# A change to a kernel

A Trainium2 kernel in Tile for eight cores. Each change is traced through the code before it is run; then its result is given, and at the end why.

## The inputs

From the reference program:

~~~python
D_MODEL = 1024
BATCH = 1
SEQ = 512
DEPTH = 2
GRID_W = 64
CTX_LEN = 256
CHUNK = 128
A_GROUPS = 4
A_W = D_MODEL // 2
A_GROUP_DIM = A_W // A_GROUPS
B_HEAD_DIM = 64
B_W = D_MODEL // 2
B_HEADS = B_W // B_HEAD_DIM
WIN_H = 8
WIN_W = 16
MIX_IN = 2 * A_W + 3 * B_W
MIX_OUT = A_W + B_W
CONV_K = 31
CONV_W = D_MODEL
FFN = 4 * D_MODEL
N_EVEN = (DEPTH + 1) // 2
N_ODD = DEPTH // 2
EPS = 1e-6
NEG = -1e30
kernel_name = "hybrid_gmlp_natten_conformer_dit"
_drawn_inputs = setup_float32
def setup_float32(seed: int = 0) -> dict:
    key = jax.random.key(0)
    ks = jax.random.split(key, 24)
    f32 = jnp.float32
    nrm = lambda k, shape, s: jax.random.normal(k, shape, f32) * s
    D = D_MODEL
    return {
        "x": nrm(ks[0], (BATCH, SEQ, D), 1.0),
        "c": nrm(ks[1], (BATCH, D), 1.0),
        "ctx": nrm(ks[2], (BATCH, CTX_LEN, D), 1.0),
        "c_ctx": nrm(ks[3], (D,), 1.0),
        "w_mod": nrm(ks[4], (DEPTH, D, 6 * D), 0.5 * D ** -0.5),
        "b_mod": nrm(ks[5], (DEPTH, 6 * D), 0.02),
        "norm_g": 1.0 + nrm(ks[6], (DEPTH, 2, D), 0.05),
        "w_in": nrm(ks[7], (N_EVEN, D, MIX_IN), D ** -0.5),
        "w_out": nrm(ks[8], (N_EVEN, MIX_OUT, D), MIX_OUT ** -0.5),
        "ln_v_g": 1.0 + nrm(ks[9], (N_EVEN, A_W), 0.05),
        "w_sp": nrm(ks[10], (N_EVEN, A_GROUPS, CHUNK, CHUNK), CHUNK ** -0.5),
        "b_sp": 1.0 + nrm(ks[11], (N_EVEN, A_GROUPS, CHUNK), 0.1),
        "rpb": nrm(ks[12], (N_EVEN, B_HEADS, 2 * WIN_H - 1, 2 * WIN_W - 1), 0.1),
        "w_pw1": nrm(ks[13], (N_ODD, D, 2 * CONV_W), D ** -0.5),
        "b_pw1": nrm(ks[14], (N_ODD, 2 * CONV_W), 0.02),
        "w_dw": nrm(ks[15], (N_ODD, CONV_K, CONV_W), CONV_K ** -0.5),
        "b_dw": nrm(ks[16], (N_ODD, CONV_W), 0.02),
        "ln_c_g": 1.0 + nrm(ks[17], (N_ODD, CONV_W), 0.05),
        "ln_c_b": nrm(ks[18], (N_ODD, CONV_W), 0.02),
        "w_pw2": nrm(ks[19], (N_ODD, CONV_W, D), CONV_W ** -0.5),
        "b_pw2": nrm(ks[20], (N_ODD, D), 0.02),
        "w_ff1": nrm(ks[21], (DEPTH, D, FFN), D ** -0.5),
        "w_ff2": nrm(ks[22], (DEPTH, FFN, D), FFN ** -0.5),
        "final_g": 1.0 + nrm(ks[23], (D,), 0.05),
    }
def setup_float32(seed=0):
    import zlib
    import numpy as np
    out = dict(_drawn_inputs(seed))
    spreads = {}
    factors = {'ctx': 129.424,
     'ln_v_g': 7.194,
     'b_sp': 3.472,
     'rpb': 52.464,
     'b_pw1': 8.0,
     'b_dw': 8.0,
     'ln_c_g': 6.062,
     'ln_c_b': 28.23,
     'b_pw2': 8.0,
     'c_ctx': 8.0}
    for name, (base, spread) in spreads.items():
        noise = np.random.default_rng([zlib.crc32(name.encode()), seed]).standard_normal(out[name].shape)
        drawn = base * np.exp(spread * noise) if base else spread * noise
        out[name] = __import__('jax').numpy.asarray(drawn.astype(out[name].dtype))
    for name, factor in factors.items():
        out[name] = (out[name] * factor).astype(out[name].dtype)
    return out
def setup_inputs():
    return {k: jnp.asarray(v).astype(jnp.bfloat16) for k, v in setup_float32(0).items()}
~~~

## The kernel

This version passes the check below. Parts that the changes do not touch are left out, as marked.

~~~python
import numpy as np
import ml_dtypes
import concourse.tile as tile
from concourse import bass, mybir
F32 = mybir.dt.float32
BF = mybir.dt.bfloat16
ACT = mybir.ActivationFunctionType
OP = mybir.AluOpType
AX = mybir.AxisListType
ALL = ("core_a", "core_b", "hbm")
PAIR = ("core_a", "core_b")
EPS = 1e-6
NEG = -1e30
def input_shard_spec():
    return {
        "x": (None, ALL, None),
        "c": (None, ALL),
        "ctx": (None, ALL, None),
        "c_ctx": (ALL,),
        "w_mod": (None, ALL, None),
        "ln_v_g": (None, ALL),
        "w_sp": (None, PAIR, None, None),
# ... lines 23 to 53 left out
def kernel(tc: tile.TileContext, ins: dict, outs: list) -> None:
# ... lines 55 to 58 left out
    with ExitStack() as es:
# ... lines 60 to 63 left out
        E = mybir.EngineType
        es.enter_context(tc.manual_schedule(engines={E.Activation, E.PE, E.DVE, E.Pool, E.SP}))
        sync, act, dve, pe, pool = nc.sync, nc.scalar, nc.vector, nc.tensor, nc.gpsimd
        LNEXP, TANH, GELU = "natural_log_exp_and_others", "exp_and_others", "gelu_apprx_tanh_and_others"
        def table(name):
            act.preload_act_table_set(name)
        def T(shape, dt, name, tag=None):
            return wp.tile(shape, dt, name=name, tag=tag or name, bufs=1)
        def R(shape, dt, name, bufs):
            return wp.tile(shape, dt, name=name, tag=name, bufs=bufs)
        def acc(name):
            return ps.tile([128, 512], F32, name=name, tag="acc", bufs=4)
        def sml(name):
            return ps.tile([128, 512], F32, name=name, tag="sml", bufs=2)
        def tps(name, dt=F32):
            return ps.tile([128, 512 if dt == F32 else 1024], dt, name=name, tag="tps", bufs=2)
        def warm(n):
            p = sml("warm")
            for i in range(n):
                pe.matmul(p[:, 0:256], ident, cst[:, 192:448], start=True, stop=True)
        def gate(load, after):
            tc.add_manual_dep(
                load.ins, after.ins.name,
                mybir.DependencyInfo(mybir.DependencyClass.Sync, mybir.DependencyReason.DATA),
                reason="load window",
            )
# ... lines 90 to 98 left out
        FS = (slice(0, 5), slice(5, 8))
# ... lines 100 to 123 left out
        act.dma_start(out=cT[:, 1:2], in_=ins["c_ctx"][:].unsqueeze(1))
        pool.dma_start(out=cT[:, 0:1], in_=ins["c"][0].unsqueeze(1))
        sync.dma_start(out=xrow[0:64, :], in_=ins["x"][0])
        pool.dma_start(out=xrow[64:96, :], in_=ins["ctx"][0])
        table(LNEXP)
        sync.dma_start(out=wm[0][:, 1024:2048], in_=ins["w_mod"][0, :, 1024:2048])
        pool.dma_start(out=cst[:, 0:448], in_=consts_d[:, 0:448])
        cc = es.enter_context(
            tc.collective(
# ... lines 133 to 135 left out
        sems = iter(cc.sems)
        pool.dma_start(out=rpb[:], in_=ins["rpb"][0, 0])
        pool.dma_start(out=stW[:], in_=ins["w_dw"][0])
        sync.dma_start(out=stA[0:96, :], in_=ins["b_mod"][:, :].rearrange("l (t f) -> (l t) f", f=128))
        sync.dma_start(out=stA[96:128, :], in_=ins["norm_g"][:, :, :].rearrange("l s (t f) -> (l s t) f", f=128))
# ... lines 141 to 143 left out
        def load_wi(j):
            base = (pid * 64, pid * 64 + 1024, pid * 64 + 2048, pid * 64 + 1536, pid * 64 + 512, pidx * 64 + 512)[j]
            return sync.dma_start(out=wi[:, :, j, :], in_=win[:, :, bass.ds(base, 64)])
# ... lines 147 to 170 left out
        def exchange(dst, src, pattern, kind):
            sem = next(sems)
            inc = cc.remote_dma_broadcast_einops(dst, src, remote_sem=sem, **{kind: pattern})
            cc.wait_inc(sem, inc, acquire=[dst])
        def gather(dst, src):
            n = len(src.shape) - 1
            f = " ".join("abc"[:n])
            exchange(dst, src, f"R p {f} -> S p R {f}", "repeat")
        def scatter(dst, src):
            n = len(src.shape) - 2
            f = " ".join("abc"[:n])
            exchange(dst, src, f"R p S {f} -> S p R {f}", "rearrange")
        def rsqrt(dst, src, tmp):
            act.activation(tmp, src, ACT.Ln, bias=epsb[0 : tmp.shape[0], :])
            return act.activation(dst, tmp, ACT.Exp, scale=-0.5)
        def bc_t(v, n=32):
            return v.unsqueeze(1).to_broadcast([128, 8, n])
        def bc_f(v, n=32):
            return v.unsqueeze(2).to_broadcast([128, 8, n])
# ... lines 190 to 195 left out
        dve.tensor_tensor(sc[:], cr[:], cT[:], OP.mult)
        def mod_mm(l, t0, n, p):
            cols = 1 if t0 or l else 2
            for j in range(n):
                t = t0 + j
                pe.matmul(
                    p[:, cols * j : cols * j + cols], wm[l][:, t * 128 : (t + 1) * 128], sc[:, 0:cols], start=True, stop=True
                )
# ... lines 204 to 206 left out
        vA_t = ps.tile([128, 1024], BF, name="vA_t", tag="acc", bufs=4)
# ... lines 208 to 220 left out
        def tb_half(j):
            p = sml("tb_ps")
            tb_p.append(p)
            for i in range(24):
                o = 24 * j + i
                pe.matmul(p[0:16, i * 15 : i * 15 + 15], oh[0:31, 47 - o : 63 - o], rpbT[:], start=True, stop=True)
# ... lines 227 to 231 left out
        gather(r_e0[:], e0[:].rearrange("p n c -> p (n c)"))
        pool.dma_start(out=cst[:, 448:1216], in_=consts_d[:, 448:1216])
        vA = T([128, 128], F32, "vA")
        dve.tensor_copy(vA[:], vA_t[:, 0:128])
# ... lines 236 to 257 left out
        def vec(l, s):
            return mv[:, l * 48 + s * 8 : l * 48 + s * 8 + 8]
        def gain(name, scale, l, s):
            a = T([128, 8], F32, name)
            o = 96 + l * 16 + s * 8
            dve.scalar_tensor_tensor(a[:], scale, 1.0, vA[:, o : o + 8], OP.add, OP.mult)
            return a
        def affine(k, dst, src, scale, shift):
            if k % 4 == 2:
                return act.activation(dst, src, ACT.Identity, bias=shift[:, k : k + 1], scale=scale[:, k : k + 1])
            else:
                eng = pool if k == 7 else dve
                return eng.tensor_scalar(dst, src, scale[:, k : k + 1], shift[:, k : k + 1], OP.mult, OP.add)
        m0 = T([128, 32], F32, "m0")
# ... lines 272 to 295 left out
        def taps(a, b):
            for j in range(a, b):
                pool.tensor_scalar(diag[:, j, :], ident, wdh[:, j : j + 1], None, OP.mult)
        taps(0, 1)
        gather(r_hc[:], hc[:])
# ... lines 301 to 323 left out
        def proj_in(dst, s, kh):
            for k in range(4 * kh, 4 * kh + 4):
                m = pe.matmul(
                    dst[:], wi[:, k, s : s + 2, :].rearrange("p a b -> p (a b)"), r_hx[kh][:, k - 4 * kh, :, :],
                    start=(k == 0), stop=(k == 7),
                )
            return m
# ... lines 331 to 335 left out
        def load_wo(q):
            for h in range(2):
                src = ins["w_out"][0, h * 512 + q * 256 : h * 512 + (q + 1) * 256, :].rearrange("(r p) f -> p r f", p=64)
                sync.dma_start(out=wo[h * 64 : (h + 1) * 64, 4 * q : 4 * q + 4, :], in_=src)
# ... lines 340 to 395 left out
        for n in range(4):
            pool.tensor_scalar(
                gn[:, n, :], gg[:, n, :], gmv[:, n, 0:1], gr[:, n : n + 1], OP.subtract, OP.mult
            )
# ... lines 400 to 415 left out
        def top(b):
            nm = R([128, 1], F32, "nm", 4)
            dve.tensor_reduce(nm[:], s_ps[b][:], AX.X, OP.max, negate=True)
            p = R([128, 512], BF, "pt", 3)
            rs = R([128, 1], F32, "rsum", 4)
            act.activation(p[:], s_ps[b][:], ACT.Exp, bias=nm[:], accum_out=rs[:])
            pt.append(p)
            rsum.append(rs)
        def normed(b):
            ri = R([128, 1], F32, "rinv", 4)
            last = dve.reciprocal(ri[:], rsum[b][:])
            d = R([128, 128], BF, "dinv", 2)
            dve.tensor_scalar(d[:], ident, ri[:], None, OP.mult)
            pn.append(d)
            return last
        def flip(b):
            t = tps("pT_ps")
            for j in range(4):
                pe.matmul(
                    t[:, j * 128 : j * 128 + 128], pt[b][:, j * 128 : j * 128 + 128], pn[b][:], start=True, stop=True
                )
            pT = R([128, 4, 128], BF, "pT", 2)
            if b:
                act.copy(pT[:].rearrange("p j t -> p (j t)"), t[:])
            else:
                dve.tensor_copy(pT[:].rearrange("p j t -> p (j t)"), t[:])
            pTs.append(pT)
        def values(b):
            kcs = (0, 8, 24, 32)[b]
            vs = [starts.index(kcs), starts.index(kcs + 16), 7, 8]
            o = sml("o_ps")
            for j in range(4):
                pe.matmul(o[:, 0:128], vt[:, vs[j], :], pTs[b][:, j, :], start=(j == 0), stop=(j == 3))
            os_.append(o)
        def mixed(b):
            return dve.tensor_copy(
                mixT[b // 2][64:128, :, 16 * (b % 2) : 16 * (b % 2) + 16],
                os_[b][64:128, 0:128].rearrange("p (r c) -> p r c", c=16),
            )
# ... lines 455 to 469 left out
        def load_f1_0(q):
            return sync.dma_start(out=wf1[0][:, 2 * q : 2 * q + 2, :], in_=f1s[0][:, 2 * q : 2 * q + 2, :])
# ... lines 472 to 478 left out
        for j in range(9):
            src = vfa[:, j, :] if j < 4 else vfb[:, j - 4, :] if j < 7 else vfc[:, j - 7, :]
            pe.transpose(vv[:, j, :], src, ident[0:64, 0:64])
        sp_ps = sml("sp_ps")
# ... lines 483 to 489 left out
        def gated(i):
            h = slice(32 * i, 32 * i + 32)
            sb = T([64, 4, 2, 32], F32, f"sb{i}")
            pool.tensor_tensor(sb[:], sgr[:, :, :, h], bsr[:, :, :, h], OP.add)
            pool.tensor_tensor(
                mixT[i][0:64, :, :].rearrange("p (n a) c -> p n a c", a=2), sb[:], ur[:, :, :, h], OP.mult
            )
# ... lines 497 to 522 left out
        def fold_in(l, s, g, w, nm, name, to=None):
# ... lines 524 to 527 left out
            def shifted():
                p = sml("fold_ps")
                for m in range(nm):
                    for k in range(8):
                        pe.matmul(
                            p[:, 32 * m : 32 * m + 32], w[:, k, m * 128 : m * 128 + 128],
                            sh[:, k : k + 1].to_broadcast([128, 32]),
                            start=(k == 0), stop=(k == 7),
                        )
                return p
            def bias(p, eng):
                src = p[:, 0 : 32 * nm].rearrange("p (m t) -> p m t", t=32)[:, :, 0]
                eng.copy(b[:], src) if eng is act else eng.tensor_copy(b[:], src)
            wo_ = w if to is None else to
            def scale(k, eng):
                if eng is act:
                    act.activation(wo_[:, k, :], w[:, k, :], ACT.Copy, scale=a[:, k : k + 1])
                else:
                    eng.tensor_scalar(wo_[:, k, :], w[:, k, :], a[:, k : k + 1], None, OP.mult)
            return b, shifted, bias, scale
        bf = [None, None]
        def project(w, src, name, half=None, n=4):
            ps2 = [tps(f"{name}a"), tps(f"{name}b")]
            for f in range(8):
                for k in range(8):
                    pe.matmul(
                        ps2[f >= n][:, (f - n * (f >= n)) * 32 : (f - n * (f >= n)) * 32 + 32], w[:, k, f * 128 : f * 128 + 128],
                        src[:, k, :], start=(k == 0), stop=(k == 7),
                    )
                if f == n - 1 and half:
                    half(ps2)
            return ps2
        def send_tokens(i, pay):
            gather(r_x[i][:], pay[:])
            sq = R([128, 8, 32], BF, "sq", 2)
            act.activation(sq[:], pay[:], ACT.Square)
            return sq
        def send_scales(i, sq):
            p = sml("st_ps")
            for k in range(8):
                pe.matmul(p[:, 0:32], onesm[:], sq[:, k, :], start=(k == 0), stop=(k == 7))
            rt = R([128, 32], F32, "rt", 2)
            rr = R([128, 32], F32, "rr", 2)
            last = rsqrt(rr[:], p[:, 0:32], rt[:])
            gather(r_r[i][:], rr[:])
            return last
        parts = []
        def residual(i, g, x, xo):
            pay = R([128, 8, 32], BF, "pay", 2)
            tmp = R([128, 8, 32], F32, "tmp", 2)
            sq = R([128, 8, 32], BF, "sq", 2)
            def half(h, banks):
                n = 4 if i else 3
                f = slice(n, 8) if h else slice(0, n)
                n = f.stop - f.start
                dve.tensor_tensor(
                    tmp[:, f, :], banks[h][:, 0 : 32 * n].rearrange("p (f t) -> p f t", t=32),
                    g[:, f].unsqueeze(2).to_broadcast([128, n, 32]), OP.mult,
                )
                last = dve.tensor_tensor(pay[:, f, :], tmp[:, f, :], x[:, f, :], OP.add)
                gather((r_xh if i else r_xq)[h][:], pay[:, f, :])
                act.activation(sq[:, f, :], pay[:, f, :], ACT.Square)
                if h:
                    pool.tensor_tensor(xo[:], tmp[:], x[:], OP.add)
                return last
            parts.append(pay)
            return half, sq
        def x_in(i, k):
            n = 4 if i else 3
            return (r_xh if i else r_xq)[k >= n][:, :, k - n * (k >= n), :]
        def load_f1(q):
            return sync.dma_start(out=wf1[1][:, 4 * q : 4 * q + 4, :], in_=f1s[1][:, 4 * q : 4 * q + 4, :])
# ... lines 600 to 613 left out
        def y1_half(banks):
            scale(5, dve)
            scale(4, act)
            half1(0, banks)
            scale(6, dve)
# ... lines 619 to 623 left out
        def ffn(l, pre, mid, after0, after1, lead=None):
            last = None
            hid = [T([128, 4, 256], BF, f"hid{l}{i}", f"hid{i}") for i in range(2)]
            for i in range(2):
                rv = r_r[i][:].rearrange("p r t -> p (r t)")
                early = []
                def mm(p, m, k0, k1):
                    for k in range(k0, k1):
                        pe.matmul(
                            p[:, 0:256], wf1s[l][:, k, m * 128 : m * 128 + 128],
                            x_in(i, k),
                            start=(k == 0), stop=(k == 7),
                        )
                if lead and i == 0:
                    for m in range(4):
                        early.append(acc("ff1_ps"))
                        mm(early[m], m, 0, 3)
                    mm(early[0], 0, 3, 8)
                    mm(early[1], 1, 3, 8)
                    lead()
                for m in range(4):
                    p = early[m] if early else acc("ff1_ps")
                    if not early or m > 1:
                        mm(p, m, 3 if early else 0, 8)
                    t = R([128, 256], F32, "ft", 3)
                    dve.tensor_tensor(t[:], p[:, 0:256], rv, OP.mult)
                    rl = R([128, 256], BF, "rl", 3)
                    act.activation(rl[:], t[:], ACT.Relu, bias=bf[l][:, m : m + 1])
                    if last is not None:
                        dve.tensor_tensor(last[0], last[1][:], last[1][:], OP.mult)
                    last = (hid[i][:, m, :], rl)
                    pre(4 * i + m)
            dve.tensor_tensor(last[0], last[1][:], last[1][:], OP.mult)
            g = vec(l, 5)
            snd = [
                [T([128, 8, n, 32], BF, f"snd{l}{i}{q}", f"snd{i}{q}") for q, n in enumerate((5, 3))] for i in range(2)
            ]
            def ff2(i, f):
                p = acc("ff2_ps")
                for m in range(4):
                    pe.matmul(
                        p[:, 0:256], wf2[l][:, m, f * 128 : f * 128 + 128], hid[i][:, m, :],
                        start=(m == 0), stop=(m == 3),
                    )
                pv = p[:, 0:256].rearrange("p (r t) -> p r t", t=32)
                dst = snd[i][f // 5][:, :, f % 5, :]
                if f == 7 or (f % 2 and not (l and i)):
                    ev = dve.tensor_scalar(dst, pv, g[:, f : f + 1], None, OP.mult)
                else:
                    ev = act.activation(dst, pv, ACT.Copy, scale=g[:, f : f + 1])
                mid(i, f, ev)
            def summed():
                p = tps("rs_ps")
                for q, n in enumerate((160, 96)):
                    for r in range(8):
                        pe.matmul(
                            p[:, 160 * q : 160 * q + n], ident, r_rs[q][:, r].rearrange("p f t -> p (f t)"),
                            start=(r == 0), stop=(r == 7),
                        )
                return p[:, 0:256].rearrange("p (f t) -> p f t", t=32)
            def summed_q(q):
                p = tps("rs_ps")
                n = (160, 96)[q]
                own = [parts[-1], xlo] if l else []
                for j, t in enumerate(own):
                    pe.matmul(p[:, 0:n], ident, t[:, FS[q], :].rearrange("p f t -> p (f t)"), start=(j == 0), stop=False)
                for r in range(8):
                    pe.matmul(
                        p[:, 0:n], ident, r_rq[q][:, r].rearrange("p f t -> p (f t)"),
                        start=(r == 0 and not own), stop=(r == 7),
                    )
                return p[:, 0:n].rearrange("p (f t) -> p f t", t=32)
            for i in range(2):
                for f in range(8):
                    ff2(i, f)
                    if i and f == 2 and after0:
                        after0(summed())
                    if f in (4, 7):
                        scatter((r_rs, r_rq)[i][f // 5][:], snd[i][f // 5][:])
            return after1(summed, summed_q)
        wf1[1] = T([128, 8, 512], BF, "wf1_1", "wm0")
        gB = T([128, 8], F32, "gB")
        gH = T([128, 8], F32, "gH")
        bgt = T([128, 1], F32, "bgt")
        bat = T([128, 1], F32, "bat")
        e2 = T([128, 48, 1], F32, "e2")
        wp1s = T([128, 8, 2, 128], BF, "wp1s", "wi")
        wp2 = T([128, 8, 1024], BF, "wp2", "wo")
        p2 = ins["w_pw2"][0].rearrange("(k p) n -> p k n", p=128)
        def load_p2(q):
            return sync.dma_start(out=wp2[:, 2 * q : 2 * q + 2, :], in_=p2[:, 2 * q : 2 * q + 2, :])
        p1 = ins["w_pw1"][0].rearrange("(k p) (s n) -> p k s n", p=128, s=2)
        def load_p1(t):
            return sync.dma_start(out=wp1[:, :, t, :], in_=p1[:, :, t, bass.ds(pid * 128, 128)])
        gate(load_p1(0), x1_sent)
        def loads0(first):
            gate(sync.dma_start(out=wf2[0][:], in_=f2s[0]), first)
            load_wm(0, 2)
            load_p1(1)
        def load_wm(a, b):
            return sync.dma_start(out=wm[1][:, 1536 * a : 1536 * b], in_=ins["w_mod"][1, :, 1536 * a : 1536 * b])
        def pre0(j):
            if j == 0:
                loads0(send_scales(1, sq1))
                taps(14, 29)
            if j == 4:
                vb_ps = tps("vb_ps", BF)
                pe.transpose(vb_ps[:, 0:35], stB[:], ident[0:35, 0:35])
                dve.tensor_copy(vB[:], vb_ps[:, 0:35])
                pool.tensor_copy(vBh[:], vB[:, 8:24].unsqueeze(2).to_broadcast([128, 16, 32]))
        def mod_prod(h):
            p = sml("e2_ps")
            mod_mm(1, 24 * h, 24, p)
            return p
        def gather_e2(h, p):
            cp = dve.tensor_copy(e2[:, 24 * h : 24 * h + 24, :], p[:, 0:24].unsqueeze(2))
            gather((r_e2a, r_e2b)[h][:], e2[:, 24 * h : 24 * h + 24, :].rearrange("p a b -> p (a b)"))
            if h == 0:
                gate(load_wm(2, 3), cp)
            return cp
        def mod_half(h, r):
            m2 = R([128, 24], F32, "m2", 2)
            dve.tensor_reduce(m2[:], r[:].rearrange("p r f -> p f r"), AX.X, OP.add)
            o = 48 + 24 * h
            dve.tensor_tensor(mv[:, o : o + 24], m2[:], vA[:, o : o + 24], OP.add)
        fold1 = []
        def mid0(i, f, ev):
            if i == 0:
                if f == 2:
                    gather_e2(0, mod_prod(0))
                if f == 6:
                    mod_half(0, r_e2a)
                    fold1.extend(fold_in(1, 0, 0, wp1[:].rearrange("p k s n -> p k (s n)"), 2, "p1", wp1s[:].rearrange("p k s n -> p k (s n)")))
                if f == 7:
                    gate(load_wm(3, 4), ev)
                return
            if f == 5:
                send_scales(0, sA[1])
            for k in {1: (0, 1), 2: (5,), 3: (2, 6), 4: (3, 7), 5: (4,)}.get(f, ()):
                fold1[3](k, act if k > 4 else dve)
        def mod_f1():
            mod_half(1, r_e2b)
            fold1.extend(fold_in(1, 3, 1, wf1[1], 4, "f1", wf1s[1]))
            bf[1] = fold1[4]
            pool.tensor_tensor(gB[:], vec(1, 2), vB[:, 24:32], OP.mult)
            pool.tensor_scalar(gH[:], vec(1, 2), 0.5, None, OP.mult)
            for i in range(2):
                pool.tensor_tensor(xb[i][:], x2[i][:], bc_f(gB[:]), OP.add)
        sA = []
        def after0_0(p):
            pay = R([128, 8, 32], BF, "pay", 2)
            dve.tensor_tensor(pay[:], p, x1[0][:], OP.add)
            sA.extend([p, send_tokens(0, pay)])
            dve.tensor_tensor(x2[0][:], p, x1[0][:], OP.add)
        def after1_0(summed, summed_q):
            pay = R([128, 8, 32], BF, "pay", 2)
            sq1 = R([128, 8, 32], BF, "sq", 2)
            pa = [pw1(0, 1)]
            ps2 = []
            def add(f, q):
                o = 5 * q
                dve.tensor_tensor(pay[:, f, :], ps2[q][:, f.start - o : f.stop - o, :], x1[1][:, f, :], OP.add)
            def send(h):
                f = slice(4 * h, 4 * h + 4)
                gather(r_xh[h][:], pay[:, f, :])
                act.activation(sq1[:, f, :], pay[:, f, :], ACT.Square)
            ps2.append(summed_q(0))
            add(slice(0, 4), 0)
            send(0)
            add(slice(4, 5), 0)
            pa.append(pw1(0, 0, None, 0, 2))
            ps2.append(summed_q(1))
            add(slice(5, 8), 1)
            send(1)
            pw1(0, 0, pa[1], 2, 8)
            last = send_scales(1, sq1)
            fold1[2](fold1[1](), dve)
            bp = fold1[0]
            pool.tensor_tensor(bat[:], bp[:, 0:1], vB[:, 33:34], OP.add)
            pool.tensor_tensor(bgt[:], bp[:, 1:2], vB[:, 34:35], OP.add)
            pool.tensor_scalar(bgt[:], bgt[:], 0.5, None, OP.mult)
            for q in range(2):
                f = FS[q]
                dve.tensor_tensor(x2[1][:, f, :], ps2[q], x1[1][:, f, :], OP.add)
            gate(load_f1(0), last)
            load_f1(1)
            return pa
        def pw1(i, s, p=None, k0=0, k1=8):
            p = acc("pw1_ps") if p is None else p
            for k in range(k0, k1):
                src = x_in(1, k) if i else r_x[0][:, :, k, :]
                pe.matmul(p[:, 0:256], wp1s[:, k, s, :], src, start=(k == 0), stop=(k == 7))
            return p
        pa0 = ffn(0, pre0, mid0, after0_0, after1_0)
        yv = ypad[:, 15:527].rearrange("p (r c) -> p r c", c=64)
        def glu(i, pw, mid=None):
            rv = r_r[i][:].rearrange("p r t -> p (r t)")
            t = R([128, 256], F32, "ft", 3)
            dve.tensor_tensor(t[:], pw[0][:, 0:256], rv, OP.mult)
            th = R([128, 256], F32, "glu", 2)
            act.activation(th[:], t[:], ACT.Tanh, bias=bgt[:], scale=0.5)
            if mid:
                mid()
            t = R([128, 256], F32, "ft", 3)
            dve.tensor_tensor(t[:], pw[1][:, 0:256], rv, OP.mult)
            return th, t
        def glu_one(th):
            th1 = R([128, 8, 32], BF, "glua", 2)
            dve.tensor_scalar(th1[:].rearrange("p r t -> p (r t)"), th[:], 1.0, None, OP.add)
            return th1
        def glu_out(i, th1, t):
            dve.scalar_tensor_tensor(
                yv[:, :, 32 * i : 32 * i + 32], t[:].rearrange("p (r t) -> p r t", t=32), bat[:], th1[:], OP.add, OP.mult
            )
        table(TANH)
        th, t0 = glu(0, pa0)
        pa1 = [acc("pw1_ps"), acc("pw1_ps")]
        for kh in range(2):
            for s in (1, 0):
                pw1(1, s, pa1[1 - s], 4 * kh, 4 * kh + 4)
        e2p = mod_prod(1)
        wf2[1] = T([128, 4, 1024], BF, "wf2_1", "wm1")
        warm(5)
        th0 = []
        th1, t1 = glu(1, pa1, lambda: th0.append(glu_one(th)))
        glu_out(0, th0[0], t0)
        th1 = glu_one(th1)
        cp = gather_e2(1, e2p)
        glu_out(1, th1, t1)
        gate(load_p2(0), cp)
        load_p2(1)
        table(LNEXP)
        cvp = [acc("cv_ps") for i in range(2)]
        N_PE = (26, 27)
        def window(i, j):
            return ypad[:, j : j + 512].rearrange("p (r c) -> p r c", c=64)[:, :, 32 * i : 32 * i + 32]
        def conv(i, a, b):
            for j in range(a, b):
                pe.matmul(cvp[i][:, 0:256], diag[:, j, :], window(i, j), start=(j == 0), stop=(j == N_PE[i] - 1))
        def conv_dve():
            os = [R([128, 8, 32], F32, "cvacc", 2) for i in range(2)]
            for n in range(31 - N_PE[0]):
                for i in range(2):
                    j = N_PE[i] + n
                    if j > 30:
                        continue
                    if n == 0:
                        dve.tensor_scalar(os[i][:], window(i, j), wdh[:, j : j + 1], vB[:, 32:33], OP.mult, OP.add)
                    else:
                        dve.scalar_tensor_tensor(os[i][:], window(i, j), wdh[:, j : j + 1], os[i][:], OP.mult, OP.add)
            return os
        def conv_out(i, o):
            cv = R([128, 8, 32], BF, "cv", 2)
            last = dve.tensor_tensor(cv[:], cvp[i][:, 0:256].rearrange("p (r t) -> p r t", t=32), o[:], OP.add)
            scatter(r_cv[i][:], cv[:])
            return last
        def conv_sq(i):
            csq = R([128, 8, 32], BF, "sq", 2)
            act.activation(csq[:], r_cv[i][:], ACT.Square)
            return csq
        def conv_sums(i, csq):
            v = r_cv[i]
            st = [sml("cst_ps") for j in range(2)]
            for k in range(8):
                pe.matmul(st[0][:, 0:32], onesm[:], v[:, k, :], start=(k == 0), stop=(k == 7))
            for k in range(8):
                pe.matmul(st[1][:, 0:32], onesm[:], csq[:, k, :], start=(k == 0), stop=(k == 7))
            return st
        def conv_stats(i, st):
            cvr = R([128, 32], F32, "cvr", 2)
            z = R([128, 8, 32], BF, "zb", 2)
            mu = R([128, 32], F32, "cm", 2)
            dve.tensor_copy(mu[:], st[0][:, 0:32])
            dve.tensor_tensor(cvr[:], mu[:], mu[:], OP.mult)
            dve.scalar_tensor_tensor(cvr[:], cvr[:], -1.0, st[1][:, 0:32], OP.mult, OP.add)
            dve.tensor_scalar(cvr[:], cvr[:], 0.0, None, OP.max)
            crs = R([128, 32], BF, "crs", 2)
            rt = R([128, 32], F32, "rt", 2)
            rsqrt(crs[:], cvr[:], rt[:])
            return z, mu, crs
        def conv_center(i, stats):
            z, mu, crs = stats
            dve.tensor_tensor(z[:], r_cv[i][:], bc_t(mu[:]), OP.subtract)
        def conv_gain(stats):
            z = stats[0]
            dve.tensor_tensor(z[:], z[:], vBh[:, 0:8], OP.mult)
        def conv_act(i, z, crs, between=None):
            dve.tensor_tensor(z[:], z[:], bc_t(crs[:]), OP.mult)
            dve.tensor_tensor(z[:], z[:], vBh[:, 8:16], OP.add)
            if between:
                between()
            zt = R([128, 8, 32], F32, "zt", 1)
            act.activation(zt[:], z[:], ACT.Tanh, scale=0.5)
            return zt, z
        def conv_silu(zt, z):
            sl = R([128, 8, 32], BF, "sl", 2)
            dve.scalar_tensor_tensor(sl[:], zt[:], 1.0, z[:], OP.add, OP.mult)
            return sl
        o0, o1 = conv_dve()
        conv(0, 0, N_PE[0])
        gate(load_p2(2), conv_out(0, o0))
        load_p2(3)
        mod_f1()
        fold1[7](0, dve)
        fold1[7](1, dve)
        conv(1, 0, 13)
        csq0 = conv_sq(0)
        fold1[7](2, act)
        vs = conv_stats(0, conv_sums(0, csq0))
        conv_center(0, vs)
        conv_gain(vs)
        table(TANH)
        conv(1, 13, N_PE[1])
        zc = conv_act(0, vs[0], vs[2], lambda: gate(sync.dma_start(out=wf2[1][:, 0:2], in_=f2s[1][:, 0:2]), conv_out(1, o1)))
        sl0 = conv_silu(*zc)
        for k in (3, 4):
            fold1[7](k, dve)
        fold1[6](fold1[5](), act)
        csq1 = conv_sq(1)
        table(LNEXP)
        warm(5)
        st1 = []
        half0, sq0 = residual(0, gH, xb[0], x3[0])
        vs = []
        def at_half(banks):
            half0(0, banks)
            st = conv_sums(1, csq1)
            fold1[7](6, act)
            vs.append(conv_stats(1, st))
            table(TANH)
        y0 = project(wp2, sl0, "y2_ps", at_half, 3)
        vs = vs[0]
        ld2 = half0(1, y0)
        for k in (5, 7):
            fold1[7](k, dve)
        gate(sync.dma_start(out=wf2[1][:, 2:4], in_=f2s[1][:, 2:4]), ld2)
        conv_center(1, vs)
        conv_gain(vs)
        zc = conv_act(1, vs[0], vs[2])
        table(LNEXP)
        sl1 = conv_silu(*zc)
        half1, sq1 = residual(1, gH, xb[1], x3[1])
        xlo = T([128, 8, 32], BF, "xlo")
        def lead1():
            send_scales(0, sq0)
            half1(1, project(wp2, sl1, "y2_ps", lambda banks: half1(0, banks)))
            pool.tensor_tensor(xlo[:], x3[1][:], parts[-1][:], OP.subtract)
        def pre1(j):
            if j == 3:
                send_scales(1, sq1)
        ov = out[0].rearrange("(r h t) (g f) -> h g t r f", h=2, t=32, g=4)
        def last_s(x4, f, sq, xg):
            act.activation(sq[:, f, :], x4[:, f, :], ACT.Square)
            n = f.stop - f.start
            dve.tensor_tensor(xg[:, f, :], x4[:, f, :], vB[:, f].unsqueeze(2).to_broadcast([128, n, 32]), OP.mult)
        def last_t(xg, f, fo_ps):
            for k in range(f.start, f.stop):
                g = k // 2
                pe.transpose(fo_ps[32 * g : 32 * g + 32, (k % 2) * 128 : (k % 2) * 128 + 128], xg[:, k, :], ident)
        def last_m(sq, f, st):
            for k in range(f.start, f.stop):
                for g in range(4):
                    pe.matmul(
                        st[32 * g : 32 * g + 32, 0:1], sq[:, k, :], onesm[:, 0:1], start=(k == 0), stop=(k == 7),
                        skip_group_check=True,
                    )
        def fo_bank():
            return ps.tile([128, 1024], BF, name="fo_ps", tag="acc", bufs=4)
        def last_r(st):
            rt = R([128, 1], F32, "rt1", 2)
            rr = R([128, 1], F32, "rr1", 2)
            rsqrt(rr[:], st[:, 0:1], rt[:])
            return rr
        def last_o(i, fo_ps, rr):
            fo = R([128, 256], BF, "fo", 2)
            op = act.activation(fo[:], fo_ps[:, 0:256], ACT.Copy, scale=rr[:])
            if i:
                fin.append(op)
            return fo
        def store(i, g, eng):
            return eng.dma_start(out=ov[i, g], in_=r_fin[i][32 * g : 32 * g + 32, :, :])
        fin = []
        x4 = [T([128, 8, 32], F32, "x40")]
        fsq = [T([128, 8, 32], BF, f"fsq{i}") for i in range(2)]
        fxg = [T([128, 8, 32], BF, f"fxg{i}") for i in range(2)]
        whole = slice(0, 8)
        rs4 = T([128, 4, 8, 32], F32, "rs4")
        def mid1(i, f, ev):
            if i and f == 2:
                h = [rs4[:, :, F, :] for F in FS]
                def level(q, n):
                    a, b = (r_rs[q][:, 0:4], r_rs[q][:, 4:8]) if n == 4 else (h[q][:, 0:n], h[q][:, n : 2 * n])
                    dve.tensor_tensor(h[q][:, 0:n], a, b, OP.add)
                def top(q):
                    dve.tensor_tensor(x4[0][:, FS[q], :], h[q][:, 0], x3[0][:, FS[q], :], OP.add)
                def gained(q):
                    n = FS[q].stop - FS[q].start
                    dve.tensor_tensor(
                        fxg[0][:, FS[q], :], x4[0][:, FS[q], :],
                        vB[:, FS[q]].unsqueeze(2).to_broadcast([128, n, 32]), OP.mult,
                    )
                for step, q, n in (
                    (level, 0, 4), (level, 0, 2), (level, 1, 4), (level, 0, 1), (level, 1, 2), (top, 0, None),
                    (level, 1, 1), (gained, 0, None), (top, 1, None), (gained, 1, None),
                ):
                    step(q, n) if n else step(q)
            if i and f == 5:
                for F in FS:
                    act.activation(fsq[0][:, F, :], x4[0][:, F, :], ACT.Square)
        def after1_1(summed, summed_q):
            st = sml("st_ps")
            last_m(fsq[0], whole, st)
            fo_ps = fo_bank()
            last_t(fxg[0], whole, fo_ps)
            p0 = summed_q(0)
            warm(3)
            p1 = summed_q(1)
            fo = last_o(0, fo_ps, last_r(st))
            for hs in (slice(0, 32), slice(32, 64), slice(64, 128)):
                gather(r_fin[0][hs], fo[hs, :])
            for g in range(2):
                store(0, g, sync)
            fo_ps = fo_bank()
            st = sml("st_ps")
            for q, f in enumerate(FS):
                n = f.stop - f.start
                p = (p0, p1)[q]
                act.activation(fsq[1][:, f, :], p, ACT.Square)
                dve.tensor_tensor(fxg[1][:, f, :], p, vB[:, f].unsqueeze(2).to_broadcast([128, n, 32]), OP.mult)
# ... lines 1053 to 1065 left out
~~~

## The check

Each version is built for the chip and then run in the instruction-level simulator with its race detector on. The run must end, and the outputs must be finite and agree with the reference within bounds. A version can fail by a data race, a semaphore race, a deadlock, NaN or inf, wrong values, a read of memory that it has not written, or a refusal by the build. The simulator fills memory that was never written with NaN and refuses most reads of bytes that still belong to an earlier tile. Tile gives a tile its slot at its first write; tiles of one tag take their slots in the order in which the code first writes them, while other ready work may be reordered; a deadlock over slots is found when the kernel is built.

## Change 1, to the kernel above

~~~diff
--- before.py
+++ after.py
@@ -832,7 +832,7 @@
             dve.tensor_scalar(th1[:].rearrange("p r t -> p (r t)"), th[:], 1.0, None, OP.add)
             return th1
         def glu_out(i, th1, t):
-            dve.scalar_tensor_tensor(
+            (dve if i else pool).scalar_tensor_tensor(
                 yv[:, :, 32 * i : 32 * i + 32], t[:].rearrange("p (r t) -> p r t", t=32), bat[:], th1[:], OP.add, OP.mult
             )
         table(TANH)
@@ -848,8 +848,8 @@
         th1, t1 = glu(1, pa1, lambda: th0.append(glu_one(th)))
         glu_out(0, th0[0], t0)
         th1 = glu_one(th1)
+        glu_out(1, th1, t1)
         cp = gather_e2(1, e2p)
-        glu_out(1, th1, t1)
         gate(load_p2(0), cp)
         load_p2(1)
         table(LNEXP)
~~~

### Trace

1. Hunk one: `glu_out` issues its `scalar_tensor_tensor` from `pool` when i is 0 and from `dve` when i is 1. It touches `yv` (a view of `ypad`), `t` (tag "ft", 3 slots), `bat`, and `th1` (tag "glua", 2 slots). Hunk two: `glu_out(1, th1, t1)` moves ahead of `cp = gather_e2(1, e2p)`. It touches `e2p` (tag "sml", 2 banks), `e2`, `r_e2b`, one semaphore from `sems`, and `gate(load_p2(0), cp)`.

2. Is the operand set legal for GpSimd? The Trainium skill, page "GPSIMD Engine Reference", says that engine cannot access PSUM. `t` comes from `R([128, 256], F32, "ft", 3)`, `th1` from `R([128, 8, 32], BF, "glua", 2)`, `bat` from `T([128, 1], F32, "bat")`; `R` and `T` both draw from `wp`. `ps` is the pool used for banks. The PSUM data `pw[1][:, 0:256]` was consumed earlier by `dve.tensor_tensor(t[:], pw[1][:, 0:256], rv, OP.mult)`. `ypad` is declared on left-out lines, but it feeds `pe.matmul` as a moving operand, and PE reads SBUF only. So no PSUM operand reaches GpSimd. Both input views have shape 128 x 8 x 32, as does the output. The Trainium skill does not say whether this particular opcode runs on GpSimd; add and mult already run there through `tensor_scalar` and `tensor_tensor`. A small refusal risk stays open.

3. Who writes the inputs of the Pool instruction? `t0` is written by DVE in `glu(0, pa0)`. `th0[0]` is written by DVE in `glu_one(th)`, called as `mid` inside `glu(1, ...)`, before the call to `glu_out(0, th0[0], t0)`. `bat` is written by `pool.tensor_tensor(bat[:], bp[:, 0:1], vB[:, 33:34], OP.add)` in `after1_0`, which ran inside `ffn(0, ...)`. The DVE inputs are ordinary tile RAW edges and become waits on Pool. For `bat`, producer and consumer cover the same 128 partitions, so each Q7 core reads only its own sixteen; the cross-core staleness in the skill's Pool warning needs a different core's partitions. The tile read is tracked besides.

4. Do the two writers now collide in `ypad`? `yv` takes columns 15..526 as r x 64. For i = 0, row r = 0 writes 15..46, r = 3 writes 207..238, r = 7 writes 463..494. For i = 1 the same rows write 47..78, 239..270 and 495..526. The sets are disjoint, so running Pool beside DVE overlaps no element. Readers such as `window(i, j)` shift by j and see both halves: j = 26 for i = 0, r = 0 covers 26..57. Thus DVE in `conv_dve` and PE in `conv` now need Pool's completion too; Tile forms that RAW edge from the write through the tile's view. No hand semaphore on these reads has to be moved.

5. Slots: "ft" is first written as glu 0 first t, `t0`, glu 1 first t, then `t1`. `t1` takes the slot of glu 0's first t, whose reader is the ACT Tanh, not Pool. The next "ft" writes, in `ffn(1)`, reach `t0`'s slot and must wait for Pool's read, which that release covers. "glua" has exactly two tiles for two slots, so `glu_one(th1)` does not wait for Pool.

6. Could Pool and DVE wait on each other? Pool's new instruction needs `t0` and `th0[0]`, both earlier on the DVE queue than `glu_one(th1)`. DVE's next need for Pool is `conv_dve`, after all of them. Earlier Pool work such as `taps(14, 29)` and the `bgt` updates precedes this point and needs no later DVE instruction. The new edges run forward only.

7. Does delaying `cp` strand a bank? `mod_prod(1)` takes one "sml" bank and `warm(5)` the other. The next "sml" request is in `conv_sums`, issued after `cp`; the old `cp` is still ahead of it on DVE. `glu_out(1)` does not depend on `cp` or on `r_e2b`. Its inputs `t1` and `th1` are already issued.

8. Do semaphores shift? `exchange` calls `next(sems)`; `glu_out` makes no exchange. So `gather_e2(1, ...)` draws the same one, on every core alike. `cp` exists before `gate(load_p2(0), cp)`, and `mod_half(1, r_e2b)` in `mod_f1` still follows the gather.

9. Values: the formula (t + bat) * th1 is unchanged, with the same operand dtypes; at most rounding of the output differs. Nothing unwritten is read.

10. Weighing: no fault is established. The riskiest new access is Pool's write to half of `ypad` beside DVE's; `yv[:, :, 32 * i : 32 * i + 32]` keeps the halves apart and tile tracking orders the readers. The residual doubt is whether the builder accepts the opcode on GpSimd. The forecast is a pass.

Verdict before the run: it passes the check (chance of passing: 84 in 100).

### Result

The version was refused by the build.

~~~text
ValueError: I-1412: Engine Pool is invalid for TensorScalarPtr instruction. Must be DVE. A scalar_tensor_tensor runs only on the Vector engine (DVE), and the compiler refuses the program. Use nc.vector.scalar_tensor_tensor
~~~

## Trying a fix

Steps 2 and 10 left open whether the opcode runs on GpSimd; the message settles it. A `scalar_tensor_tensor`, which it calls TensorScalarPtr, runs only on DVE. The added line `(dve if i else pool).scalar_tensor_tensor(` issues it from `pool` in the call `glu_out(0, th0[0], t0)`; the call with i = 1 stays legal. The moved `glu_out(1, th1, t1)` has no part in it. The other printed uses of this instruction, in `gain`, `conv_dve`, `conv_stats` and `conv_silu`, are on `dve`. A repair has to keep half 0 on Pool with instructions that Pool takes: `tensor_scalar` adds `bat` into `t`, then `tensor_tensor` multiplies by `th1` into `yv`. Sending half 0 back to `dve` would drop the change's purpose.

~~~diff
--- before.py
+++ after.py
@@ -833,5 +833,9 @@
             return th1
         def glu_out(i, th1, t):
-            (dve if i else pool).scalar_tensor_tensor(
+            if i == 0:
+                pool.tensor_scalar(t[:], t[:], bat[:], None, OP.add)
+                pool.tensor_tensor(yv[:, :, 0:32], t[:].rearrange("p (r t) -> p r t", t=32), th1[:], OP.mult)
+                return
+            dve.scalar_tensor_tensor(
                 yv[:, :, 32 * i : 32 * i + 32], t[:].rearrange("p (r t) -> p r t", t=32), bat[:], th1[:], OP.add, OP.mult
             )
~~~

Both Pool forms already stand in the kernel: `affine` and `taps` give `tensor_scalar` a per-partition scalar, and `xlo` mixes F32 and BF in `tensor_tensor`. The sum stays F32 in `t0`, which has no other reader, so no tile or byte is added. Both instructions cover the same 128 partitions, and tile tracking orders them and the next "ft" writer. What remains is a race or wait that the build refusal hid, perhaps around the later `gather_e2`; none is seen. Chance of passing: 88 in 100.

The patched version passed the check.

The run confirms that the build takes `pool.tensor_scalar` and `pool.tensor_tensor` here and that no hidden race or wait followed; the patched version was not run on a chip. It cures the fault. It gives up the single fused instruction for half 0 and overwrites `t0`. The dtypes in "`xlo` mixes F32 and BF" rest partly on a guess: `x3` is declared on left-out lines. Neither hunk was tested alone.

## Why change 1 failed

The rule comes from the builder's message: the fused `scalar_tensor_tensor` is tied to one engine, and having its operands in SBUF does not lift that. It attaches to the operation, not to a per-partition scalar as such: `taps` in the passing kernel issues `pool.tensor_scalar` with `wdh[:, j : j + 1]`. Before the change, the fixed `dve` in `glu_out` kept the line legal. The build refused the failing version, so no program exists and nothing reaches a chip.

The trace in hindsight. Step 2 went wrong. It asked the right question, then answered it with "add and mult already run there through `tensor_scalar` and `tensor_tensor`" and left only "A small refusal risk". That took the legality of the ALU operations for the legality of the fused instruction. Memory placement and shapes were checked; the instruction form was not settled.

The printed kernel gave a strong hint though not proof. Every printed `scalar_tensor_tensor` of the passing kernel goes through `dve`, `glu_out` included, while the printed Pool elementwise calls are `tensor_scalar`, `tensor_tensor` and `tensor_copy`.

Step 10 repeats the error: "no fault is established" rests on that open point. The columns in step 4, the "ft" and "glua" slots in step 5 and the "sml" requests in step 7 hold. Step 6 has one inexact sentence, "DVE's next need for Pool is `conv_dve`": before it, the DVE call `glu_out(1, th1, t1)` already reads `bat`, which Pool wrote in `after1_0`. That write is earlier Pool work, so the step's conclusion stands, and the patched version passed with the reordering kept.

To carry over. When a change moves an instruction to another engine, check that the engine accepts that exact instruction, not merely its ALU operations; per the message, `scalar_tensor_tensor` belongs to DVE alone, so a move to Pool has to build the result from instructions that Pool accepts, here a `tensor_scalar` and a `tensor_tensor`.
